# A change to a kernel

A Trainium2 kernel in raw Bass for eight cores. Each change is traced through the code before it is run; then its result is given, and at the end why.

## The inputs

From the reference program:

~~~python
D_MODEL = 1024
BATCH = 2
SEQ = 8192
DEPTH = 1
POOL_WIDTH = D_MODEL // 2
POOL_WINDOWS = (2, 4, 8, 16)
POOL_GROUPS = len(POOL_WINDOWS)
POOL_GROUP_WIDTH = POOL_WIDTH // POOL_GROUPS
HEAD_DIM = 64
N_Q_HEADS = (D_MODEL // 2) // HEAD_DIM
N_KV_HEADS = 2
GQA_GROUP = N_Q_HEADS // N_KV_HEADS
ATTN_WIDTH = N_Q_HEADS * HEAD_DIM
KV_WIDTH = N_KV_HEADS * HEAD_DIM
WINDOW = 128
BLOCK = 128
ROPE_THETA = 10000.0
N_BRANCHES = 2
RMS_EPS = 1e-5
IN_WIDTHS = (POOL_WIDTH, POOL_WIDTH, ATTN_WIDTH, KV_WIDTH, KV_WIDTH, ATTN_WIDTH, N_BRANCHES * D_MODEL)
IN_COLS = int(sum(IN_WIDTHS))
SPLIT_POINTS = [int(v) for v in np.cumsum(IN_WIDTHS)[:-1]]
def setup_inputs(seed: int = 0) -> dict:
    key = jax.random.key(seed)
    ks = jax.random.split(key, 11)
    f32 = jnp.float32
    x = jax.random.normal(ks[0], (BATCH, SEQ, D_MODEL), f32)
    norm_gain = 1.0 + 0.02 * jax.random.normal(ks[1], (DEPTH, D_MODEL), f32)
    w_in = jax.random.normal(ks[2], (DEPTH, D_MODEL, IN_COLS), f32) * D_MODEL ** -0.5
    pool_w = jax.random.normal(ks[3], (DEPTH, POOL_GROUPS, POOL_GROUP_WIDTH, POOL_GROUP_WIDTH), f32) * POOL_GROUP_WIDTH ** -0.5
    pool_scale = 1.0 + 0.1 * jax.random.normal(ks[4], (DEPTH, POOL_WIDTH), f32)
    attn_sinks = 0.5 * jax.random.normal(ks[5], (DEPTH, N_Q_HEADS), f32)
    w_branch_pool = jax.random.normal(ks[6], (DEPTH, POOL_WIDTH, D_MODEL), f32) * POOL_WIDTH ** -0.5
    w_branch_attn = jax.random.normal(ks[7], (DEPTH, ATTN_WIDTH, D_MODEL), f32) * ATTN_WIDTH ** -0.5
    w_out = jax.random.normal(ks[8], (DEPTH, D_MODEL, D_MODEL), f32) * D_MODEL ** -0.5
    final_gain = 1.0 + 0.02 * jax.random.normal(ks[9], (D_MODEL,), f32)
    return {"x": x, "norm_gain": norm_gain, "w_in": w_in, "pool_w": pool_w,
            "pool_scale": pool_scale, "attn_sinks": attn_sinks,
            "w_branch_pool": w_branch_pool, "w_branch_attn": w_branch_attn,
            "w_out": w_out, "final_gain": final_gain}
~~~

## The kernel

This version passes the check below. Parts that the changes do not touch are left out, as marked.

~~~python
import contextlib
import numpy as np
import concourse.bass as bass
import concourse.mybir as mybir
from concourse.bass_utils import run_bass_kernel_spmd
F32 = mybir.dt.float32
BF16 = mybir.dt.bfloat16
AF = mybir.ActivationFunctionType
ALU = mybir.AluOpType
NCORES = 8
D = 1024
SEQ = 8192
T = 2048
W = 512
NS = T // W
NT = 4
IN_COLS = 4352
RMS_EPS = 1e-5
C_K, C_V, C_PU, C_Q, C_Z, C_PZ, C_G0, C_G1 = 0, 128, 256, 768, 1280, 1792, 2304, 3328
CS_GAIN, CS_PSC, CS_SINK, CS_INVC, CS_NEGH, NCST = 0, 8, 12, 20, 84, 85
HALO = -1
LAST = (NS - 1, NT - 1)
class Plan:
    def __init__(self):
        self.steps = []
        self.nth = {}
        self.bank = {}
        self.held = {}
        self.count = {}
        self.free = list(range(8))
        self.holder = {}
    def add(self, *st):
        n = self.count.get(st[0], 0) + 1
        self.count[st[0]] = n
        self.nth[st] = n
        self.steps.append(st)
        return st
    def one(self, *st):
        for b in self.free:
            if b >= 4:
                break
        else:
            b = self.free[0]
        self.free.remove(b)
        self.bank[st] = b
        self.held[st] = [self.holder[b]] if b in self.holder else []
        self.holder[b] = st
        return self.add(*st)
    def two(self, *st):
        best = None
        for p in (0, 2, 4, 6):
            if p in self.free and p + 1 in self.free:
                age = max(self.free.index(p), self.free.index(p + 1)) + (100 if p >= 4 else 0)
                if best is None or age < best[0]:
                    best = (age, p)
        p = best[1]
        self.bank[st] = p
        self.held[st] = []
        for b in (p, p + 1):
            self.free.remove(b)
            if b in self.holder and self.holder[b] not in self.held[st]:
                self.held[st].append(self.holder[b])
            self.holder[b] = st
        return self.add(*st)
    def give(self, st):
        b = self.bank[st]
        self.free.append(b)
        if st[0] in ("S", "PV", "O"):
            self.free.append(b + 1)
def make_plan():
    pl = Plan()
    def chunk(*st):
        pl.give(pl.one(*st))
    def norm_tile(s, t):
        chunk("TR", s, t)
# ... lines 76 to 116 left out
    def a2(s):
        for c in range(4):
            chunk("QK", s, c)
            yield ("pf" if (s == 0 and c == 1) else None)
        yield
        chunk("PU", s, 0)
        pl.add("PF", s, 0)
        yield
    def pz(s, g):
        chunk("PZ", s, g)
        pl.add("PW", s, g)
    def b(s):
        pend = False
        pfin = None
        chunk("Z", s, 0)
        pz(s, 0)
        yield
        for t in range(NT):
            pl.give(pl.two("S", s, t, 0))
            if t > 0:
                chunk("Z", s, t)
            if pend:
                chunk("FT", s, t - 1)
            if pfin is not None:
                pl.add("PF", s, pfin)
                pfin = None
            yield
            pl.give(pl.two("S", s, t, 1))
            if t > 0:
                pz(s, t)
            yield ("qfree" if t == 3 else None)
            pv = pl.two("PV", s, t, 0)
            if t < 3:
                chunk("PU", s, t + 1)
                pfin = t + 1
            yield
            pl.add("PV1", s, t)
            pl.add("FD", s, t)
            pl.give(pv)
            pend = True
            yield
        yield
        chunk("FT", s, 3)
        yield
# ... lines 161 to 190 left out
    def chain(*gs):
        for g in gs:
            yield from g
    def drive(gens, ahead=None, on_qfree=None):
        gens = [g if isinstance(g, tuple) else (g, 1) for g in gens]
        while gens:
# ... lines 197 to 225 left out
def build_program():
    nc = bass.Bass("TRN2", target_bir_lowering=False)
    def din(name, shape):
        return nc.dram_tensor(name, list(shape), F32, kind="ExternalInput").ap()
# ... lines 230 to 241 left out
    msk_d = din("masks", [128, 512])
    id_d = din("ident", [128, 128])
    out_c = nc.dram_tensor("out_c", [T, D], F32, kind="ExternalOutput").ap()
    pl = make_plan()
    nth, held, bankof = pl.nth, pl.held, pl.bank
    es = contextlib.ExitStack()
    def sb(name, shape, dt):
        return es.enter_context(nc.sbuf_tensor("sb_" + name, list(shape), dt))
    sems = {}
    def sem(name):
        if name not in sems:
            sems[name] = es.enter_context(nc.semaphore("s_" + name))
        return sems[name]
    with es:
# ... lines 256 to 261 left out
        cst = sb("cst", [128, NCST], F32)
        fg = sb("fg", [128, D], F32)
        msk = sb("msk", [128, 512], BF16)
        idb = sb("idb", [128, 128], BF16)
        esink = sb("esink", [128, 8], F32)
        psc = sb("psc", [128, 4], F32)
        xa = [sb(f"xa{i}", [128, D], F32) for i in range(2)]
        xs = [sb(f"xs{i}", [128, D], BF16) for i in range(2)]
        hT = [sb(f"hT{i}", [128, 8, W], BF16) for i in range(2)]
        qf = sb("qkf", [128, W], F32)
        tf = sb("t2", [128, W], F32)
        cs = sb("cs", [128, W], F32)
        sn = sb("sn", [128, W], F32)
        qT = sb("qT", [128, 4, W], BF16)
        kZ = [sb(f"kZ{i}", [128, 9 * 128], BF16) for i in range(2)]
        vA = sb("vA", [128, 9, 2, 65], BF16)
        sz = sb("sz", [128, 512], F32)
        PT = [sb(f"PT{i}", [128, 2, 4, 128], BF16) for i in range(2)]
        go = [sb(f"go{i}", [128, 512], BF16) for i in range(2)]
        goT = [sb(f"goT{i}", [128, 4, W], BF16) for i in range(2)]
        pu = sb("pu", [128, 16 + W], F32)
        pA = sb("pA", [128, 16 + W], F32)
        pB = sb("pB", [128, 16 + W], F32)
        csh, snh = pA[:, 0:128], pB[:, 0:128]
        hist = sb("hist", [128, 4, 16], F32)
        pooled = sb("pooled", [128, W], F32)
        spz = sb("spz", [128, W], F32)
        gpT = [sb(f"gpT{i}", [128, 4, W], BF16) for i in range(2)]
        sg0 = sb("sg0", [128, W], F32)
        sg1 = sb("sg1", [128, W], F32)
        mT = sb("mT", [128, 8, W], BF16)
        ro = [sb(f"ro{i}", [128, D], F32) for i in range(2)]
# ... lines 294 to 299 left out
        ps = es.enter_context(nc.psum_tensor("ps", [128, 8 * 512], F32))
        xbuf = [xa[0], xa[1], ro[0], ro[1]]
        def bank(i, n=512):
            return ps[:, i * 512:i * 512 + n]
        def bank_bf(i):
            return ps[:, i * 512:(i + 1) * 512].bitcast(BF16)
        def pair(i):
            return ps[:, i * 512:(i + 2) * 512]
        FREES = {"TR": "dve_hT", "V": "act_v", "QK": "dve_cos", "HP": "dve_hist", "PU": "act_pu",
# ... lines 309 to 314 left out
        for st in pl.steps:
# ... lines 316 to 331 left out
        def tile_no(s, t):
            return 0 if s == HALO else 1 + NT * s + t
        def kslot(s, t):
            return tile_no(s, t) % 9
        stat = {}
        for st in pl.steps:
            if st[0] in ("SQ", "OQ"):
                stat[st] = len(stat)
        def fresh(seen, name, v):
            if seen.get(name, 0) >= v:
                return False
            seen[name] = v
            return True
        with nc.Block() as block:
            @block.sync
            def _(e):
                e.dma_start(out=xa[0][:, :], in_=x_h[:, :]).then_inc(sem("x0"), 16)
                e.dma_start(out=cst[:, :], in_=cst_d[:, :]).then_inc(sem("cst"), 16)
                e.dma_start(out=qf[:, 0:128], in_=id_d[:, :]).then_inc(sem("id"), 16)
                e.dma_start(out=tf[:, 0:512], in_=msk_d[:, :]).then_inc(sem("msk"), 16)
                e.dma_start(out=csh, in_=cos_d[:, 0:128]).then_inc(sem("csh"), 16)
                e.dma_start(out=snh, in_=sin_d[:, 0:128]).then_inc(sem("snh"), 16)
                for st in pl.steps:
                    k, s = st[0], (st[1] if len(st) > 1 else None)
                    if k in ("LX", "LR"):
                        i, was = xslot[st], xprev[st]
# ... lines 358 to 363 left out
                    elif k == "LT":
                        if s > 0:
                            e.wait_ge(sem("dve_rope"), nth[("QK", s - 1, 3)])
                        c0 = 128 + s * W
                        e.dma_start(out=cs[:, :], in_=cos_d[:, c0:c0 + W]).then_inc(sem("cs"), 16)
                        e.dma_start(out=sn[:, :], in_=sin_d[:, c0:c0 + W]).then_inc(sem("sn"), 16)
                    elif k == "WLATE":
                        e.dma_start(out=fg[:, :], in_=fg_d[:, :]).then_inc(sem("fg"), 16)
# ... lines 372 to 385 left out
            def _(e):
                def wload(dst, src, name):
                    e.dma_start(out=dst, in_=src, max_dma_last_dim=4096).then_inc(sem("w_" + name), 16)
                def wcols(c0, n, name):
                    wload(w_in[:, :, c0:c0 + n], w_in_d[:, :, c0:c0 + n], name)
                def rstd(j, name, v):
                    c = j % 4
                    e.wait_ge(sem(name), v)
                    e.tensor_scalar(out=st_ms[:, c:c + 1], in0=st_ss[:, c:c + 1], scalar1=1.0 / D, scalar2=RMS_EPS,
                                    op0=ALU.mult, op1=ALU.add).then_inc(sem("pool_ms"), 1)
                    e.wait_ge(sem("pool_ms"), j + 1)
                    e.tensor_tensor(out=st_rs[:, c:c + 1], in0=st_ms[:, c:c + 1],
                                    in1=cst[:, CS_NEGH:CS_NEGH + 1], op=ALU.pow).then_inc(sem("pool_rstd"), 1)
                adds = 0
                npu = 0
                e.memset(vA[:, :, :, :], 1.0).then_inc(sem("pool_ones"), 1)
                wcols(C_K, 256, "kv")
                wload(pw, pw_d[:, :, :], "pw")
                wload(puT, puT_d[:, :, :], "puT")
                wcols(C_Q, 512, "q")
                wcols(C_Z, 512, "z")
                e.wait_ge(sem("cst"), 16)
                for st in pl.steps:
                    k, s = st[0], (st[1] if len(st) > 1 else None)
# ... lines 410 to 421 left out
                    elif k == "PU":
# ... lines 423 to 425 left out
                        if s == 0:
                            e.wait_ge(sem("dve_hist"), nth[("HP", HALO, g)])
                        e.tensor_copy(out=pu[:, 0:16], in_=hist[:, g, :]).then_inc(sem("pool_hist"), 1)
                        npu += 2
                        e.wait_ge(sem("pool_hist"), npu - 1)
                        e.tensor_copy(out=hist[:, g, :], in_=pu[:, W:W + 16]).then_inc(sem("pool_hist"), 1)
                        if npu > 2:
                            e.wait_ge(sem("dve_pooled"), nth[("PF", s, g)] - 1)
                        else:
                            e.wait_ge(sem("dve_rope"), nth[("QK", HALO, 4)])
                        e.tensor_tensor(out=pA[:, 1:n], in0=pu[:, 1:n], in1=pu[:, 0:n - 1],
                                        op=ALU.add).then_inc(sem("pool_add"), 1)
                        adds += 1
                        a, b_, sh, lo = pA, pB, 2, 1
                        while sh < 2 << g:
                            lo2 = lo + sh
                            e.wait_ge(sem("pool_add"), adds)
                            e.tensor_tensor(out=b_[:, lo2:n], in0=a[:, lo2:n], in1=a[:, lo2 - sh:n - sh],
                                            op=ALU.add).then_inc(sem("pool_add"), 1)
                            adds += 1
                            a, b_, sh, lo = b_, a, sh * 2, lo2
                    elif k == "BA":
                        e.wait_ge(sem("dve_bp"), nth[st])
                        e.wait_ge(sem("dve_ba"), nth[st])
                        if s > 0 and st[2] == 0:
                            e.wait_ge(sem("pe_o"), nth[("O1", s - 1, 3)])
                        e.tensor_tensor(out=mT[:, st[2], :], in0=sg0[:, :], in1=sg1[:, :],
                                        op=ALU.add).then_inc(sem("pool_m"), 1)
                    elif k == "OQ" and st[1:] == LAST:
# ... lines 455 to 461 left out
                        e.tensor_tensor(out=st_rs[:, c:c + 1], in0=st_ms[:, c:c + 1],
                                        in1=cst[:, CS_NEGH:CS_NEGH + 1], op=ALU.pow).then_inc(sem("pool_rstd"), 1)
                    elif k == "OQ":
                        rstd(stat[st], "act_so", nth[st])
            @block.tensor
            def _(e):
                seen = {}
                def bank_free(st):
                    for h in held[st]:
                        if fresh(seen, FREES[h[0]], nth[h]):
                            e.wait_ge(sem(FREES[h[0]]), nth[h])
# ... lines 473 to 488 left out
                def tm_chunk(st, c0, n, wname):
                    s, t = st[1], st[2]
                    if fresh(seen, "dve_hT", nth[("TR", s, t)]):
                        e.wait_ge(sem("dve_hT"), nth[("TR", s, t)])
                    if fresh(seen, "w_" + wname, 16):
                        e.wait_ge(sem("w_" + wname), 16)
                    bank_free(st)
                    for kc in range(8):
                        mm = e.matmul(bank(bankof[st], n), lhsT=hT[s % 2][:, kc, t * 128:(t + 1) * 128],
                                      rhs=w_in[:, kc, c0:c0 + n], start=(kc == 0), stop=(kc == 7))
                    return mm
                e.wait_ge(sem("dve_id"), 1)
                for st in pl.steps:
                    k, s = st[0], (st[1] if len(st) > 1 else None)
# ... lines 503 to 513 left out
                    elif k == "QK":
                        if st[2] == 4:
                            fm_chunk(st, C_K, "kv", 128 if s == HALO else W).then_inc(sem("pe_qk"), 1)
                        else:
                            fm_chunk(st, C_Q + st[2] * 128, "q").then_inc(sem("pe_qk"), 1)
                    elif k == "HP":
                        fm_chunk(st, C_PU + st[2] * 128, None, 128).then_inc(sem("pe_hp"), 1)
                    elif k == "PU":
                        fm_chunk(st, C_PU + st[2] * 128, None).then_inc(sem("pe_pu"), 1)
                    elif k == "PZ":
                        fm_chunk(st, C_PZ + st[2] * 128, "pz").then_inc(sem("pe_pz"), 1)
# ... lines 525 to 536 left out
                    elif k == "S":
                        t, g = st[2], st[3]
                        if fresh(seen, "dve_rope", nth[("QK", s, 3)]):
                            e.wait_ge(sem("dve_rope"), nth[("QK", s, 3)])
                        bank_free(st)
                        rq = qT[:, :, t * 128:(t + 1) * 128]
# ... lines 543 to 576 left out
                    elif k == "BP":
                        oc = st[2]
                        if fresh(seen, "dve_gp", nth[("PW", s, 3)]):
                            e.wait_ge(sem("dve_gp"), nth[("PW", s, 3)])
                        if fresh(seen, "w_bp", 16):
                            e.wait_ge(sem("w_bp"), 16)
# ... lines 583 to 622 left out
            def _(e):
                e.wait_ge(sem("cst"), 16)
                e.activation(out=esink[:, :], in_=cst[:, CS_SINK:CS_SINK + 8], func=AF.Exp).then_inc(sem("act_esink"), 1)
                for st in pl.steps:
                    k, s = st[0], (st[1] if len(st) > 1 else None)
# ... lines 628 to 653 left out
                    elif k == "V":
# ... lines 655 to 657 left out
                        e.activation(out=vA[:, kslot(s, st[2]), :, 0:64],
                                     in_=bank(bankof[st], 128).rearrange("p (g d) -> p g d", g=2),
                                     func=AF.Copy).then_inc(sem("act_v"), 1)
                    elif k == "FA":
                        e.wait_ge(sem("pe_fa"), nth[st])
                        e.activation(out=w_in[:, st[2], C_PU:C_PU + 512], in_=bank(bankof[st]),
                                     func=AF.Copy).then_inc(sem("act_fold"), 1)
                    elif k == "PU":
                        e.wait_ge(sem("pe_pu"), nth[st])
                        if nth[st] > 1:
                            e.wait_ge(sem("dve_pooled"), nth[st] - 1)
                        e.activation(out=pu[:, 16:16 + W], in_=bank(bankof[st]), func=AF.Copy).then_inc(sem("act_pu"), 1)
                    elif k == "PZ":
                        e.wait_ge(sem("pe_pz"), nth[st])
                        if nth[st] > 1:
                            e.wait_ge(sem("dve_gp"), nth[st] - 1)
                        e.activation(out=spz[:, :], in_=bank(bankof[st]), func=AF.Tanh, scale=0.5).then_inc(sem("act_spz"), 1)
                    elif k == "Z":
                        e.wait_ge(sem("pe_z"), nth[st])
                        if nth[st] > 1:
                            e.wait_ge(sem("dve_go"), nth[st] - 1)
                        e.activation(out=sz[:, :], in_=bank(bankof[st]), func=AF.Tanh, scale=0.5).then_inc(sem("act_sz"), 1)
                    elif k == "S":
                        g = st[3]
                        e.wait_ge(sem("pe_s"), nth[st])
                        e.activation(out=PT[g][:, :, :, :].rearrange("p a j q -> p (a j q)"), in_=pair(bankof[st]),
                                     func=AF.Exp, scale=0.125).then_inc(sem("act_exp"), 1)
                    elif k == "FT":
                        t = st[2]
                        e.wait_ge(sem("pe_goT"), nth[st])
                        e.activation(out=goT[s % 2][:, :, t * 128:(t + 1) * 128],
                                     in_=bank_bf(bankof[st])[:, 0:512].rearrange("p (c q) -> p c q", c=4),
                                     func=AF.Copy, scale=0.5).then_inc(sem("act_goT"), 1)
                    elif k == "G0":
                        e.wait_ge(sem("pe_g0"), nth[st])
                        if nth[st] > 1:
                            e.wait_ge(sem("pool_m"), nth[st] - 1)
                        if s > 0 and st[2] == 0:
                            e.wait_ge(sem("act_so"), NT * s)
                        e.activation(out=sg0[:, :], in_=bank(bankof[st]), func=AF.Tanh, scale=0.5).then_inc(sem("act_g0"), 1)
                    elif k == "G1":
                        e.wait_ge(sem("pe_g1"), nth[st])
                        if nth[st] > 1:
                            e.wait_ge(sem("pool_m"), nth[st] - 1)
                        e.activation(out=sg1[:, :], in_=bank(bankof[st]), func=AF.Tanh, scale=0.5).then_inc(sem("act_g1"), 1)
                    elif k == "OQ":
                        i = xslot[("LR",) + st[1:]]
# ... lines 705 to 720 left out
            def _(e):
                seen = {}
                for g in range(2):
                    e.memset(kZ[g][:, :], 0.0).then_inc(sem("dve_zero"), 1)
                e.wait_ge(sem("id"), 16)
                e.tensor_copy(out=idb[:, :], in_=qf[:, 0:128]).then_inc(sem("dve_id"), 1)
                e.wait_ge(sem("msk"), 16)
                e.tensor_copy(out=msk[:, :], in_=tf[:, 0:512]).then_inc(sem("dve_id"), 1)
                e.wait_ge(sem("cst"), 16)
                e.tensor_scalar(out=psc[:, :], in0=cst[:, CS_PSC:CS_PSC + 4], scalar1=0.5, scalar2=None,
                                op0=ALU.mult).then_inc(sem("dve_psc"), 1)
                e.wait_ge(sem("act_esink"), 1)
                gain_b = cst[:, CS_GAIN:CS_GAIN + 8].unsqueeze(2).to_broadcast([128, 8, 128])
                for st in pl.steps:
                    k, s = st[0], (st[1] if len(st) > 1 else None)
                    if k == "TR":
                        t = st[2]
# ... lines 738 to 741 left out
                            e.wait_ge(sem("pe_hp"), 4)
                        e.tensor_tensor(out=hT[s % 2][:, :, t * 128:(t + 1) * 128],
                                        in0=bank_bf(bankof[st]).rearrange("p (k t) -> p k t", k=8), in1=gain_b,
                                        op=ALU.mult).then_inc(sem("dve_hT"), 1)
                    elif k == "QK":
                        n = 128 if s == HALO else W
                        c_, s_ = (csh, snh) if s == HALO else (cs, sn)
                        if s == HALO:
                            e.wait_ge(sem("csh"), 16)
                            e.wait_ge(sem("snh"), 16)
                        elif st[2] == 4:
                            e.wait_ge(sem("cs"), 16 * (s + 1))
                            e.wait_ge(sem("sn"), 16 * (s + 1))
                        e.wait_ge(sem("pe_qk"), nth[st])
                        if nth[st] > 1:
                            e.wait_ge(sem("dve_rope"), nth[st] - 1)
                        else:
                            e.wait_ge(sem("dve_id"), 2)
                            e.wait_ge(sem("dve_zero"), 2)
                        src = bank(bankof[st], n)
                        e.tensor_tensor(out=tf[0:64, 0:n], in0=src[64:128, :], in1=s_[64:128, 0:n],
                                        op=ALU.mult).then_inc(sem("dve_sin"), 1)
                        e.tensor_tensor(out=tf[64:128, 0:n], in0=src[0:64, :], in1=s_[0:64, 0:n],
                                        op=ALU.mult).then_inc(sem("dve_sin"), 1)
                        e.tensor_tensor(out=qf[:, 0:n], in0=src, in1=c_[:, 0:n],
                                        op=ALU.mult).then_inc(sem("dve_cos"), 1)
                        if st[2] != 4 and s > 0:
                            e.wait_ge(sem("pe_s"), nth[("S", s - 1, 3, 1)])
                        e.wait_ge(sem("dve_sin"), 2 * nth[st])
                        e.wait_ge(sem("dve_cos"), nth[st])
                        if st[2] != 4:
                            e.tensor_tensor(out=qT[:, st[2], :], in0=qf[:, 0:n], in1=tf[:, 0:n],
                                            op=ALU.add).then_inc(sem("dve_rope"), 1)
                        else:
                            k0 = kslot(s, 0) * 128
                            for r in range(0, 128, 32):
                                if r == 96:
                                    e.wait_ge(sem("dve_kpart"), 3 * (s + 2))
                                e.tensor_tensor(out=kZ[r // 32 % 2][r:r + 32, k0:k0 + n], in0=qf[r:r + 32, 0:n],
                                                in1=tf[r:r + 32, 0:n], op=ALU.add
                                                ).then_inc(sem("dve_kpart" if r < 96 else "dve_rope"), 1)
                    elif k == "FB":
                        e.wait_ge(sem("pe_fb"), nth[st])
                        e.tensor_copy(out=w_in[:, st[2], C_PU:C_PU + 512],
                                      in_=bank(bankof[st])).then_inc(sem("dve_fold"), 1)
                    elif k == "HP":
                        e.wait_ge(sem("pe_hp"), nth[st])
                        e.tensor_copy(out=hist[:, st[2], :],
                                      in_=bank(bankof[st], 128)[:, 112:128]).then_inc(sem("dve_hist"), 1)
                    elif k == "PF":
                        g = st[2]
                        w = 2 << g
                        cur, oth = (pA, pB) if g in (0, 2) else (pB, pA)
                        adds = 10 * s + (1, 3, 6, 10)[g]
                        e.wait_ge(sem("pool_add"), adds)
                        if nth[st] > 1:
                            e.wait_ge(sem("dve_gp"), nth[st] - 1)
                        op = e.scalar_tensor_tensor(out=pooled[:, :], in0=cur[:, 16:16 + W], scalar=1.0 / w,
                                                    in1=pu[:, 16:16 + W], op0=ALU.mult, op1=ALU.subtract)
                        if s > 0:
                            op.then_inc(sem("dve_pooled"), 1)
                        else:
                            op.then_inc(sem("dve_edge"), 1)
                            ic = cst[:, CS_INVC + g * 16:CS_INVC + (g + 1) * 16]
                            e.tensor_tensor(out=oth[:, 0:16], in0=cur[:, 16:32], in1=ic,
                                            op=ALU.mult).then_inc(sem("dve_edge"), 1)
                            e.wait_ge(sem("dve_edge"), 2 * g + 2)
                            e.tensor_tensor(out=pooled[:, 0:16], in0=oth[:, 0:16], in1=pu[:, 16:32],
                                            op=ALU.subtract).then_inc(sem("dve_pooled"), 1)
                    elif k == "PZ":
                        e.wait_ge(sem("act_spz"), nth[st])
                        e.scalar_tensor_tensor(out=spz[:, :], in0=spz[:, :], scalar=1.0, in1=bank(bankof[st]),
                                               op0=ALU.add, op1=ALU.mult).then_inc(sem("dve_spz"), 1)
                    elif k == "PW":
                        g = st[2]
                        e.wait_ge(sem("dve_pooled"), nth[("PF", s, g)])
                        e.wait_ge(sem("dve_spz"), nth[st])
                        if g == 0 and s >= 2:
                            e.wait_ge(sem("pe_bp"), nth[("BP", s - 2, 7)])
                        if g == 0 and s == 0:
                            e.wait_ge(sem("dve_psc"), 1)
                        e.scalar_tensor_tensor(out=gpT[s % 2][:, g, :], in0=pooled[:, :], scalar=psc[:, g:g + 1],
                                               in1=spz[:, :], op0=ALU.mult, op1=ALU.mult).then_inc(sem("dve_gp"), 1)
                    elif k == "Z":
                        e.wait_ge(sem("act_sz"), nth[st])
                        e.scalar_tensor_tensor(out=sz[:, :], in0=sz[:, :], scalar=1.0, in1=bank(bankof[st]),
                                               op0=ALU.add, op1=ALU.mult).then_inc(sem("dve_sz"), 1)
                    elif k == "S":
                        t, g = st[2], st[3]
# ... lines 831 to 834 left out
                        e.tensor_tensor(out=PT[g][:, :, :, :], in0=PT[g][:, :, :, :], in1=mk,
                                        op=ALU.mult).then_inc(sem("dve_mask"), 1)
                    elif k == "FD":
                        t = st[2]
                        oa = bankof[("PV", s, t, 0)]
                        O = pair(oa).rearrange("p (g c) -> p g c", g=2)[:, :, 0:260].rearrange("p g (j e) -> p g j e", e=65)
# ... lines 841 to 849 left out
                        z4 = sz[:, :].rearrange("p (g j d) -> p g j d", g=2, j=4)
                        e.tensor_tensor(out=z4, in0=z4, in1=rb, op=ALU.mult).then_inc(sem("dve_szr"), 1)
                        e.wait_ge(sem("dve_szr"), nth[st])
                        if nth[st] > 2:
                            e.wait_ge(sem("pe_goT"), nth[st] - 2)
                        e.tensor_tensor(out=go[t % 2][:, :].rearrange("p (g j d) -> p g j d", g=2, j=4),
                                        in0=O[:, :, :, 0:64], in1=z4, op=ALU.mult).then_inc(sem("dve_go"), 1)
                    elif k == "BA":
                        oc = st[2]
                        e.wait_ge(sem("pe_bp"), nth[st])
                        e.wait_ge(sem("act_g0"), nth[st])
                        e.scalar_tensor_tensor(out=sg0[:, :], in0=sg0[:, :], scalar=1.0, in1=bank(bankof[("BP", s, oc)]),
                                               op0=ALU.add, op1=ALU.mult).then_inc(sem("dve_bp"), 1)
                        e.wait_ge(sem("pe_ba"), nth[st])
                        e.wait_ge(sem("act_g1"), nth[st])
                        e.scalar_tensor_tensor(out=sg1[:, :], in0=sg1[:, :], scalar=1.0, in1=bank(bankof[st]),
                                               op0=ALU.add, op1=ALU.mult).then_inc(sem("dve_ba"), 1)
                    elif k == "O1":
                        x = ("LR",) + st[1:]
                        i = xslot[x]
                        e.wait_ge(sem(f"x{i}"), 16 * xload[x])
                        if st[1:] == LAST:
                            y = bankof[("O",) + st[1:]]
                            e.wait_ge(sem("pe_o0"), 1)
                            e.scalar_tensor_tensor(out=xbuf[i][:, 0:512], in0=bank(y), scalar=0.5, in1=xbuf[i][:, 0:512],
                                                   op0=ALU.mult, op1=ALU.add).then_inc(sem("dve_res0"), 1)
                            e.wait_ge(sem("pe_o"), nth[st])
                            e.scalar_tensor_tensor(out=xbuf[i][:, 512:], in0=bank(y + 1), scalar=0.5, in1=xbuf[i][:, 512:],
                                                   op0=ALU.mult, op1=ALU.add).then_inc(sem("dve_res"), 1)
                            continue
                        e.wait_ge(sem("pe_o"), nth[st])
# ... lines 881 to 883 left out
                    elif k == "OE":
# ... lines 885 to 889 left out
                        if st[1:] == LAST:
                            e.scalar_tensor_tensor(out=xbuf[i][:, 0:512], in0=xbuf[i][:, 0:512],
                                                   scalar=st_rs[:, j % 4:j % 4 + 1], in1=fg[:, 0:512],
                                                   op0=ALU.mult, op1=ALU.mult).then_inc(sem("dve_y0"), 1)
                            e.scalar_tensor_tensor(out=xbuf[i][:, 512:], in0=xbuf[i][:, 512:],
                                                   scalar=st_rs[:, j % 4:j % 4 + 1], in1=fg[:, 512:],
                                                   op0=ALU.mult, op1=ALU.mult).then_inc(sem("dve_y"), 1)
                            continue
                        e.scalar_tensor_tensor(out=xbuf[i][:, :], in0=xbuf[i][:, :], scalar=st_rs[:, j % 4:j % 4 + 1],
                                               in1=fg[:, :], op0=ALU.mult, op1=ALU.mult).then_inc(sem("dve_y"), 1)
    return nc
def _host_layout(x, norm_gain, w_in, pool_w, pool_scale, attn_sinks, w_branch_pool, w_branch_attn, w_out, final_gain):
# ... lines 902 to 924 left out
    for c in range(NCORES):
# ... lines 926 to 928 left out
        m["x_c"] = np.ascontiguousarray(x[b, p0:p0 + T])
        m["x_h"] = np.ascontiguousarray(x[b, p0 - 128:p0]) if p0 > 0 else np.zeros((128, D), f32)
        pos = np.arange(p0 - 128, p0 + T, dtype=np.float64)
        ang = (pos.astype(f32)[None, :] * inv_freq.astype(f32)[:, None]).astype(f32).astype(np.float64)
        cosr, sinr = np.cos(ang).astype(f32), np.sin(ang).astype(f32)
        m["cosT"] = np.ascontiguousarray(np.tile(cosr, (4, 1)))
        m["sinT"] = np.ascontiguousarray(np.concatenate([sinr, sinr, -sinr, -sinr], axis=0))
        m["masks"] = np.ascontiguousarray(np.concatenate([mp, mc, mp if p0 > 0 else np.zeros_like(mp), mc], axis=1))
        cst = np.zeros((128, NCST), f32)
        cst[:, CS_GAIN:CS_GAIN + 8] = np.asarray(norm_gain[0], f32).reshape(8, 128).T
        cst[:, CS_PSC:CS_PSC + 4] = np.asarray(pool_scale[0], f32).reshape(4, 128).T
        cst[:, CS_SINK:CS_SINK + 8] = np.asarray(attn_sinks[0], f32)[None, :]
        for g in range(4):
            wdw = 2 << g
            cntv = np.minimum(np.arange(p0, p0 + 16) + 1, wdw).astype(f32)
            cst[:, CS_INVC + g * 16:CS_INVC + (g + 1) * 16] = (1.0 / cntv)[None, :]
        cst[:, CS_NEGH] = -0.5
        m["cst"] = cst
        maps.append(m)
    return maps
_NC_CACHE = {}
def kernel(x, norm_gain, w_in, pool_w, pool_scale, attn_sinks, w_branch_pool, w_branch_attn, w_out, final_gain):
    maps = _host_layout(x, norm_gain, w_in, pool_w, pool_scale, attn_sinks, w_branch_pool, w_branch_attn, w_out,
                        final_gain)
    if "nc" not in _NC_CACHE:
        _NC_CACHE["nc"] = build_program()
    res = run_bass_kernel_spmd(_NC_CACHE["nc"], maps, core_ids=list(range(NCORES)))
    out = np.empty((2, SEQ, D), np.float32)
    for c in range(NCORES):
        b, j = divmod(c, 4)
        out[b, j * T:(j + 1) * T] = res.results[c]["out_c"]
    return out
~~~

## The check

Each version is built for the chip and then run in the instruction-level simulator with its race detector on. The run must end, and the outputs must be finite and agree with the reference within bounds. A version can fail by a data race, a semaphore race, a deadlock, NaN or inf, wrong values, a read of memory that it has not written, or a refusal by the build. The simulator fills memory that was never written with NaN and refuses most reads of bytes that still belong to an earlier tile.

## Change 1, to the kernel above

~~~diff
--- before.py
+++ after.py
@@ -120,14 +120,12 @@
             yield ("pf" if (s == 0 and c == 1) else None)
         yield
         chunk("PU", s, 0)
-        pl.add("PF", s, 0)
         yield
     def pz(s, g):
         chunk("PZ", s, g)
         pl.add("PW", s, g)
     def b(s):
         pend = False
-        pfin = None
         chunk("Z", s, 0)
         pz(s, 0)
         yield
@@ -137,9 +135,6 @@
                 chunk("Z", s, t)
             if pend:
                 chunk("FT", s, t - 1)
-            if pfin is not None:
-                pl.add("PF", s, pfin)
-                pfin = None
             yield
             pl.give(pl.two("S", s, t, 1))
             if t > 0:
@@ -148,7 +143,6 @@
             pv = pl.two("PV", s, t, 0)
             if t < 3:
                 chunk("PU", s, t + 1)
-                pfin = t + 1
             yield
             pl.add("PV1", s, t)
             pl.add("FD", s, t)
@@ -269,7 +263,7 @@
         xs = [sb(f"xs{i}", [128, D], BF16) for i in range(2)]
         hT = [sb(f"hT{i}", [128, 8, W], BF16) for i in range(2)]
         qf = sb("qkf", [128, W], F32)
-        tf = sb("t2", [128, W], F32)
+        tf = [sb(f"t2{i}", [128, W], F32) for i in range(2)]
         cs = sb("cs", [128, W], F32)
         sn = sb("sn", [128, W], F32)
         qT = sb("qT", [128, 4, W], BF16)
@@ -284,7 +278,6 @@
         pB = sb("pB", [128, 16 + W], F32)
         csh, snh = pA[:, 0:128], pB[:, 0:128]
         hist = sb("hist", [128, 4, 16], F32)
-        pooled = sb("pooled", [128, W], F32)
         spz = sb("spz", [128, W], F32)
         gpT = [sb(f"gpT{i}", [128, 4, W], BF16) for i in range(2)]
         sg0 = sb("sg0", [128, W], F32)
@@ -348,7 +341,7 @@
                 e.dma_start(out=xa[0][:, :], in_=x_h[:, :]).then_inc(sem("x0"), 16)
                 e.dma_start(out=cst[:, :], in_=cst_d[:, :]).then_inc(sem("cst"), 16)
                 e.dma_start(out=qf[:, 0:128], in_=id_d[:, :]).then_inc(sem("id"), 16)
-                e.dma_start(out=tf[:, 0:512], in_=msk_d[:, :]).then_inc(sem("msk"), 16)
+                e.dma_start(out=tf[0][:, :], in_=msk_d[:, :]).then_inc(sem("msk"), 16)
                 e.dma_start(out=csh, in_=cos_d[:, 0:128]).then_inc(sem("csh"), 16)
                 e.dma_start(out=snh, in_=sin_d[:, 0:128]).then_inc(sem("snh"), 16)
                 for st in pl.steps:
@@ -398,6 +391,7 @@
                                     in1=cst[:, CS_NEGH:CS_NEGH + 1], op=ALU.pow).then_inc(sem("pool_rstd"), 1)
                 adds = 0
                 npu = 0
+                edge = 0
                 e.memset(vA[:, :, :, :], 1.0).then_inc(sem("pool_ones"), 1)
                 wcols(C_K, 256, "kv")
                 wload(pw, pw_d[:, :, :], "pw")
@@ -429,8 +423,8 @@
                         npu += 2
                         e.wait_ge(sem("pool_hist"), npu - 1)
                         e.tensor_copy(out=hist[:, g, :], in_=pu[:, W:W + 16]).then_inc(sem("pool_hist"), 1)
-                        if npu > 2:
-                            e.wait_ge(sem("dve_pooled"), nth[("PF", s, g)] - 1)
+                        if nth[st] > 1:
+                            e.wait_ge(sem("dve_gp"), nth[st] - 1)
                         else:
                             e.wait_ge(sem("dve_rope"), nth[("QK", HALO, 4)])
                         e.tensor_tensor(out=pA[:, 1:n], in0=pu[:, 1:n], in1=pu[:, 0:n - 1],
@@ -444,6 +438,31 @@
                                             op=ALU.add).then_inc(sem("pool_add"), 1)
                             adds += 1
                             a, b_, sh, lo = b_, a, sh * 2, lo2
+                        e.wait_ge(sem("pool_add"), adds)
+                        op = e.scalar_tensor_tensor(out=b_[:, 16:16 + W], in0=a[:, 16:16 + W], scalar=1.0 / (2 << g),
+                                                    in1=pu[:, 16:16 + W], op0=ALU.mult, op1=ALU.subtract)
+                        if s > 0:
+                            op.then_inc(sem("pool_pooled"), 1)
+                        else:
+                            op.then_inc(sem("pool_edge"), 1)
+                            ic = cst[:, CS_INVC + g * 16:CS_INVC + (g + 1) * 16]
+                            e.tensor_tensor(out=b_[:, 0:16], in0=a[:, 16:32], in1=ic,
+                                            op=ALU.mult).then_inc(sem("pool_edge"), 1)
+                            edge += 2
+                            e.wait_ge(sem("pool_edge"), edge)
+                            e.tensor_tensor(out=b_[:, 16:32], in0=b_[:, 0:16], in1=pu[:, 16:32],
+                                            op=ALU.subtract).then_inc(sem("pool_pooled"), 1)
+                    elif k == "QK":
+                        n = 128 if s == HALO else W
+                        i = nth[st] % 2
+                        s_ = snh if s == HALO else sn
+                        if s == HALO:
+                            e.wait_ge(sem("snh"), 16)
+                        elif st[2] == 4:
+                            e.wait_ge(sem("sn"), 16 * (s + 1))
+                        e.wait_ge(sem("act_swap"), 2 * nth[st])
+                        e.tensor_tensor(out=tf[i][:, 0:n], in0=tf[i][:, 0:n], in1=s_[:, 0:n],
+                                        op=ALU.mult).then_inc(sem("pool_sin"), 1)
                     elif k == "BA":
                         e.wait_ge(sem("dve_bp"), nth[st])
                         e.wait_ge(sem("dve_ba"), nth[st])
@@ -662,10 +681,21 @@
                         e.wait_ge(sem("pe_fa"), nth[st])
                         e.activation(out=w_in[:, st[2], C_PU:C_PU + 512], in_=bank(bankof[st]),
                                      func=AF.Copy).then_inc(sem("act_fold"), 1)
+                    elif k == "QK":
+                        n = 128 if s == HALO else W
+                        i = nth[st] % 2
+                        e.wait_ge(sem("pe_qk"), nth[st])
+                        if nth[st] > 2:
+                            e.wait_ge(sem("dve_rope"), nth[st] - 2)
+                        else:
+                            e.wait_ge(sem("dve_id"), 2)
+                        src = bank(bankof[st], n)
+                        e.activation(out=tf[i][0:64, 0:n], in_=src[64:128, :], func=AF.Copy).then_inc(sem("act_swap"), 1)
+                        e.activation(out=tf[i][64:128, 0:n], in_=src[0:64, :], func=AF.Copy).then_inc(sem("act_swap"), 1)
                     elif k == "PU":
                         e.wait_ge(sem("pe_pu"), nth[st])
                         if nth[st] > 1:
-                            e.wait_ge(sem("dve_pooled"), nth[st] - 1)
+                            e.wait_ge(sem("pool_pooled"), nth[st] - 1)
                         e.activation(out=pu[:, 16:16 + W], in_=bank(bankof[st]), func=AF.Copy).then_inc(sem("act_pu"), 1)
                     elif k == "PZ":
                         e.wait_ge(sem("pe_pz"), nth[st])
@@ -725,7 +755,7 @@
                 e.wait_ge(sem("id"), 16)
                 e.tensor_copy(out=idb[:, :], in_=qf[:, 0:128]).then_inc(sem("dve_id"), 1)
                 e.wait_ge(sem("msk"), 16)
-                e.tensor_copy(out=msk[:, :], in_=tf[:, 0:512]).then_inc(sem("dve_id"), 1)
+                e.tensor_copy(out=msk[:, :], in_=tf[0][:, :]).then_inc(sem("dve_id"), 1)
                 e.wait_ge(sem("cst"), 16)
                 e.tensor_scalar(out=psc[:, :], in0=cst[:, CS_PSC:CS_PSC + 4], scalar1=0.5, scalar2=None,
                                 op0=ALU.mult).then_inc(sem("dve_psc"), 1)
@@ -745,32 +775,27 @@
                                         op=ALU.mult).then_inc(sem("dve_hT"), 1)
                     elif k == "QK":
                         n = 128 if s == HALO else W
-                        c_, s_ = (csh, snh) if s == HALO else (cs, sn)
+                        i = nth[st] % 2
+                        c_ = csh if s == HALO else cs
                         if s == HALO:
                             e.wait_ge(sem("csh"), 16)
-                            e.wait_ge(sem("snh"), 16)
                         elif st[2] == 4:
                             e.wait_ge(sem("cs"), 16 * (s + 1))
-                            e.wait_ge(sem("sn"), 16 * (s + 1))
-                        e.wait_ge(sem("pe_qk"), nth[st])
+                        e.wait_ge(sem("act_swap"), 2 * nth[st])
                         if nth[st] > 1:
                             e.wait_ge(sem("dve_rope"), nth[st] - 1)
                         else:
                             e.wait_ge(sem("dve_id"), 2)
                             e.wait_ge(sem("dve_zero"), 2)
                         src = bank(bankof[st], n)
-                        e.tensor_tensor(out=tf[0:64, 0:n], in0=src[64:128, :], in1=s_[64:128, 0:n],
-                                        op=ALU.mult).then_inc(sem("dve_sin"), 1)
-                        e.tensor_tensor(out=tf[64:128, 0:n], in0=src[0:64, :], in1=s_[0:64, 0:n],
-                                        op=ALU.mult).then_inc(sem("dve_sin"), 1)
                         e.tensor_tensor(out=qf[:, 0:n], in0=src, in1=c_[:, 0:n],
                                         op=ALU.mult).then_inc(sem("dve_cos"), 1)
                         if st[2] != 4 and s > 0:
                             e.wait_ge(sem("pe_s"), nth[("S", s - 1, 3, 1)])
-                        e.wait_ge(sem("dve_sin"), 2 * nth[st])
+                        e.wait_ge(sem("pool_sin"), nth[st])
                         e.wait_ge(sem("dve_cos"), nth[st])
                         if st[2] != 4:
-                            e.tensor_tensor(out=qT[:, st[2], :], in0=qf[:, 0:n], in1=tf[:, 0:n],
+                            e.tensor_tensor(out=qT[:, st[2], :], in0=qf[:, 0:n], in1=tf[i][:, 0:n],
                                             op=ALU.add).then_inc(sem("dve_rope"), 1)
                         else:
                             k0 = kslot(s, 0) * 128
@@ -778,7 +803,7 @@
                                 if r == 96:
                                     e.wait_ge(sem("dve_kpart"), 3 * (s + 2))
                                 e.tensor_tensor(out=kZ[r // 32 % 2][r:r + 32, k0:k0 + n], in0=qf[r:r + 32, 0:n],
-                                                in1=tf[r:r + 32, 0:n], op=ALU.add
+                                                in1=tf[i][r:r + 32, 0:n], op=ALU.add
                                                 ).then_inc(sem("dve_kpart" if r < 96 else "dve_rope"), 1)
                     elif k == "FB":
                         e.wait_ge(sem("pe_fb"), nth[st])
@@ -788,39 +813,20 @@
                         e.wait_ge(sem("pe_hp"), nth[st])
                         e.tensor_copy(out=hist[:, st[2], :],
                                       in_=bank(bankof[st], 128)[:, 112:128]).then_inc(sem("dve_hist"), 1)
-                    elif k == "PF":
-                        g = st[2]
-                        w = 2 << g
-                        cur, oth = (pA, pB) if g in (0, 2) else (pB, pA)
-                        adds = 10 * s + (1, 3, 6, 10)[g]
-                        e.wait_ge(sem("pool_add"), adds)
-                        if nth[st] > 1:
-                            e.wait_ge(sem("dve_gp"), nth[st] - 1)
-                        op = e.scalar_tensor_tensor(out=pooled[:, :], in0=cur[:, 16:16 + W], scalar=1.0 / w,
-                                                    in1=pu[:, 16:16 + W], op0=ALU.mult, op1=ALU.subtract)
-                        if s > 0:
-                            op.then_inc(sem("dve_pooled"), 1)
-                        else:
-                            op.then_inc(sem("dve_edge"), 1)
-                            ic = cst[:, CS_INVC + g * 16:CS_INVC + (g + 1) * 16]
-                            e.tensor_tensor(out=oth[:, 0:16], in0=cur[:, 16:32], in1=ic,
-                                            op=ALU.mult).then_inc(sem("dve_edge"), 1)
-                            e.wait_ge(sem("dve_edge"), 2 * g + 2)
-                            e.tensor_tensor(out=pooled[:, 0:16], in0=oth[:, 0:16], in1=pu[:, 16:32],
-                                            op=ALU.subtract).then_inc(sem("dve_pooled"), 1)
                     elif k == "PZ":
                         e.wait_ge(sem("act_spz"), nth[st])
                         e.scalar_tensor_tensor(out=spz[:, :], in0=spz[:, :], scalar=1.0, in1=bank(bankof[st]),
                                                op0=ALU.add, op1=ALU.mult).then_inc(sem("dve_spz"), 1)
                     elif k == "PW":
                         g = st[2]
-                        e.wait_ge(sem("dve_pooled"), nth[("PF", s, g)])
+                        e.wait_ge(sem("pool_pooled"), nth[("PU", s, g)])
+                        pooled = pB if g in (0, 2) else pA
                         e.wait_ge(sem("dve_spz"), nth[st])
                         if g == 0 and s >= 2:
                             e.wait_ge(sem("pe_bp"), nth[("BP", s - 2, 7)])
                         if g == 0 and s == 0:
                             e.wait_ge(sem("dve_psc"), 1)
-                        e.scalar_tensor_tensor(out=gpT[s % 2][:, g, :], in0=pooled[:, :], scalar=psc[:, g:g + 1],
+                        e.scalar_tensor_tensor(out=gpT[s % 2][:, g, :], in0=pooled[:, 16:16 + W], scalar=psc[:, g:g + 1],
                                                in1=spz[:, :], op0=ALU.mult, op1=ALU.mult).then_inc(sem("dve_gp"), 1)
                     elif k == "Z":
                         e.wait_ge(sem("act_sz"), nth[st])
@@ -932,7 +938,7 @@
         ang = (pos.astype(f32)[None, :] * inv_freq.astype(f32)[:, None]).astype(f32).astype(np.float64)
         cosr, sinr = np.cos(ang).astype(f32), np.sin(ang).astype(f32)
         m["cosT"] = np.ascontiguousarray(np.tile(cosr, (4, 1)))
-        m["sinT"] = np.ascontiguousarray(np.concatenate([sinr, sinr, -sinr, -sinr], axis=0))
+        m["sinT"] = np.ascontiguousarray(np.concatenate([-sinr, -sinr, sinr, sinr], axis=0))
         m["masks"] = np.ascontiguousarray(np.concatenate([mp, mc, mp if p0 > 0 else np.zeros_like(mp), mc], axis=1))
         cst = np.zeros((128, NCST), f32)
         cst[:, CS_GAIN:CS_GAIN + 8] = np.asarray(norm_gain[0], f32).reshape(8, 128).T
~~~

### Trace

1. The diff in order.
 - Plan: the `PF` steps and `pfin` go.
 - SBUF: `tf` becomes two [128,512] F32 buffers and `pooled` goes.
 - Sync: the mask DMA lands in `tf[0]`.
 - Pool: counter `edge`. The `PU` guard becomes `dve_gp`. The pooled subtraction moves here, into `b_`, on `pool_edge`/`pool_pooled`. A new `QK` branch multiplies `tf[i]` by sin in place (`pool_sin`).
 - ACT: a new `QK` branch copies the PSUM halves swapped into `tf[i]` (`act_swap`). `PU` waits on `pool_pooled`.
 - DVE: the mask copy reads `tf[0]`. `QK` drops the two sin products, `PF` goes, and `PW` reads pA or pB.
 - Host: the sin signs are flipped.

2. Space. `pooled` frees 2048 bytes per partition and the second `tf` takes 2048. The net is zero. One more semaphore name is used than before.

3. Signs. The old code gave `tf[0:64] = src[64:128]*s_[64:128]` with rows 64–127 equal to -sin, and `tf[64:128] = src[0:64]*(+sin)`. Now ACT puts src[64:128] in rows 0–63 and the product uses `s_[0:64]`, now -sin. Rows 64–127 get src[0:64] times +sin. Each half repeats the same two 32-row blocks, so the values agree.

4. Is the mask or a live `tf` overwritten? `i = nth % 2`.
 - QK 1 (halo, n=128) uses tf[1], QK 2 uses tf[0], and QK 3 uses tf[1].
 - QK 1 and 2 wait `dve_id` 2, whose second increment is the mask copy out of tf[0].
 - QK 3 waits `dve_rope` 1. That increment sits on the r=96 add of the halo keys, behind `dve_kpart` 3*(−1+2)=3, so all four readers of tf[1] are done.
 - A middle one, QK 12, waits `dve_rope` 10. QK 10 was the last user of tf[0], and its final add also waited for `pool_sin` 10, so Pool's write is finished too.
 - With one halo QK and five per stage, the last is QK 21, which waits 19. Closed.

5. Does every reader see a finished `tf`? ACT increments `act_swap` twice per QK. Pool waits `2*nth`, then multiplies in place. DVE waits `pool_sin` nth before its adds. Each semaphore has one incrementing engine, in plan order, and ACT running one QK ahead only raises the count. The halo writes and reads just columns 0:128.

6. Can ACT and DVE meet in the same PSUM bank? The Trainium skill's PSUM page makes any two engines on one bank and quadrant a collision, reads included. DVE waits `act_swap` 2*nth before `qf = src*c_`, so ACT's reads have finished. `FREES["QK"]` is `dve_cos`, incremented only after that wait, so PE cannot reuse the bank under ACT either. ACT's swaps start at partitions 64 and 0, which are quadrant starts, and write fp32 to SBUF.

7. Are the sin tables replaced while Pool reads them? `LT` waits `dve_rope` of QK(s−1,3). DVE reaches that increment after `pool_sin` for that QK. Pool waits `sn` at chunk 4, the one placed first in each stage as in DVE's branch, and later chunks follow on the same queue. For the halo, `snh` is pB[:,0:128] and Pool waits its DMA. The first `PU` waits `dve_rope` of the halo key before writing pA, and pB only later.

8. Where does the pooled result land?
 - g=0: no loop trip, a=pA, b_=pB.
 - g=1: one trip, a=pB, b_=pA.
 - g=2: two trips, b_=pB.
 - g=3: three trips (sh 2, 4, 8), b_=pA.

 DVE's `pB if g in (0, 2) else pA` matches, and its slice `16:16 + W` matches. `wait_ge(pool_add, adds)` precedes the subtraction, so any add that read b_ has finished and a is complete.

9. The edge. At s=0, g=0, the subtraction fills pB[16:528] and the product fills pB[0:16], for `pool_edge` 2. The wait for 2 precedes the rewrite of pB[16:32]. At g=3 the wait is 8. Columns 0:16 of b_ are scratch and `PW` never reads them. For s>0 only the full subtraction runs. `cst` was waited for before the loop.

10. Does the next `PU` destroy a pooled tile still being read? PU 2 waits `dve_gp` 1, PU 9 waits 8, and the last, PU 16, waits 15. PU and PW both go g=0..3 per stage, so this covers the previous `PW`. The wait precedes the first add into pA, and pB is written later still. Before it, Pool writes only pu[:,0:16] and hist, neither read by `PW`.

11. ACT's rewrite of pu[:,16:528] waits `pool_pooled` nth−1. The final Pool instruction has then finished, and each earlier add was waited for. Is the hist copy out of pu[:,W:W+16] covered? Issue order alone does not prove completion across the eight cores. However, each core starts the next instruction after its own share of the last, and an instruction completes only when all cores are done. A later add's completion therefore covers the earlier copy. Closed.

12. Is there a wait cycle?
 - PU(s,t+1) is placed after pz(s,t), so its `dve_gp` is from an earlier step.
 - For PU(s,0), the old `PF` directly after it on DVE already needed PW(s−1,3) earlier on that queue. The same placement serves the Pool wait. `drive` is partly left out, but this follows from the old code running.
 - PW(s,g) needs PU(s,g), which stands ahead of it: PU(s,0) from `a2`, the others one trip earlier.
 - In one QK the chain is PE, ACT, Pool, DVE, and ACT's `dve_rope` target is two QKs back.

 No printed wait points forward through the new edges.

13. Stale names. No printed line still uses `dve_sin`, `dve_edge`, `dve_pooled` or `nth[("PF", …)]`. Lines 410–421 and 423–425 are left out and are not judged.

14. Operands on Pool. The sin product and the edge operations are `tensor_tensor` on fp32 SBUF with matching partitions, as Pool already runs. PSUM is never touched, since ACT carries the halves out first. `e.scalar_tensor_tensor` is new to this queue. The Trainium skill does not say whether Pool accepts it, so a refusal by the build stays the only open point.

15. Forecast. No certain fault was found. The riskiest new access is Pool's reuse of pA and pB while `PW` reads them, closed by `e.wait_ge(sem("dve_gp"), nth[st] - 1)`. The two-engine read of the QK bank is closed by DVE's `act_swap` wait. A pass is expected, with a refusal of the new Pool instruction as the main alternative.

Verdict before the run: it passes the check (chance of passing: 70 in 100).

### Result

The version was refused by the build.

~~~text
ValueError: I-231: Engine Pool is invalid for TensorScalarPtr instruction. Must be DVE. A scalar_tensor_tensor runs only on the Vector engine (DVE), and the compiler refuses the program. Use nc.vector.scalar_tensor_tensor
  line 960, in kernel: _NC_CACHE["nc"] = build_program()
  line 378, in build_program: @block.gpsimd
  line 442, in _: op = e.scalar_tensor_tensor(out=b_[:, 16:16 + W], in0=a[:, 16:16 + W], scalar=1.0 / (2 << g),
~~~

## Trying a fix

The build says that engine Pool is invalid for TensorScalarPtr and that `scalar_tensor_tensor` runs only on DVE. Its line 442 is the subtraction that change 1 added to Pool's `PU` branch, a point step 14 left open. The other printed `scalar_tensor_tensor` calls are all in the DVE block. A repair can keep `a * 1/(2 << g) - pu` on Pool with accepted instructions: `rstd` already runs `tensor_scalar` there, and the window adds run `tensor_tensor`. The product can land in `b_`, which the preceding `pool_add` wait leaves unused. The subtraction then runs in place after its own completion wait, whose target is `nth[st]` because each `PU` makes one product. Moving the instruction back to DVE would undo the change's purpose.

~~~diff
--- before.py
+++ after.py
@@ -440,6 +440,9 @@
                             a, b_, sh, lo = b_, a, sh * 2, lo2
                         e.wait_ge(sem("pool_add"), adds)
-                        op = e.scalar_tensor_tensor(out=b_[:, 16:16 + W], in0=a[:, 16:16 + W], scalar=1.0 / (2 << g),
-                                                    in1=pu[:, 16:16 + W], op0=ALU.mult, op1=ALU.subtract)
+                        e.tensor_scalar(out=b_[:, 16:16 + W], in0=a[:, 16:16 + W], scalar1=1.0 / (2 << g), scalar2=None,
+                                        op0=ALU.mult).then_inc(sem("pool_scaled"), 1)
+                        e.wait_ge(sem("pool_scaled"), nth[st])
+                        op = e.tensor_tensor(out=b_[:, 16:16 + W], in0=b_[:, 16:16 + W], in1=pu[:, 16:16 + W],
+                                             op=ALU.subtract)
                         if s > 0:
                             op.then_inc(sem("pool_pooled"), 1)
~~~

Both replacement instructions have forms that Pool already runs, and the `pool_scaled` wait separates the product from its in-place reader. The existing `pool_edge` and `pool_pooled` increments stay on the same later operations, so their counts hold. The patch adds one semaphore and no SBUF. The remaining risk is a second fault hidden by the refusal, in the new `QK` split or in a left-out line; the printed waits make a pass more likely. Chance of passing: 80 in 100.

The patched version passed the check.

The run confirms that the build accepts both new Pool instructions and that the version passes; the patched version was not run on a chip. The patch cures the fault and keeps the subtraction on Pool, but gives up the fused form for two dependent instructions. DVE, before `PW`, was the other place. The claim that both replacements have "forms that Pool already runs" was too wide: `rstd` passes `scalar2=RMS_EPS`, not `None`, and no printed Pool line of the passing kernel uses `ALU.subtract`.

## Why change 1 failed

The rule comes from the message: only the Vector engine may run a `scalar_tensor_tensor`, so building stops at this call, before any semaphore or value matters. In the passing kernel the same call stood in the `PF` branch on the Vector engine, where it was legal.

On a chip. The build refuses this version, so no program exists and nothing reaches a chip.

The trace in hindsight. Step 14 stopped short. It named the right instruction, "`e.scalar_tensor_tensor` is new to this queue", but left its legality open, and step 15 wrongly forecast a pass. The printed passing code gave a hint: Pool's own lines use `tensor_scalar`, `tensor_tensor`, `tensor_copy` and `memset`, while every printed `scalar_tensor_tensor` stands in the Vector block. That pattern warranted more weight on a refusal by the build, though the printed code alone does not prove one.

Step 12 is not proved by the printed lines alone, since `drive` is partly left out and its argument for PU(s,0) rests on the old code having run. Its conclusion held, because the patched version keeps these waits and its run ended.

Step 11 takes a later add's completion as proof that the earlier history copy has finished. That rests on each Q7 core working in order. An instruction completes only when all cores are done, so the inference is likely sound. The patched version passed without a further wait for that copy.

To carry over. When a change moves a fused operation such as `scalar_tensor_tensor` from the Vector queue to Pool, check that Pool accepts that instruction form before tracing its waits. A form that appears only on the Vector engine in the passing code is a warning sign.
